# A change to a kernel

A Trainium2 kernel in Tile. Each change is traced through the code before it is run; then its result is given, and at the end why.

## The inputs

From the reference program:

~~~python
D_MODEL = 2048
BATCH = 1
SEQ = 256
DEPTH = 1
DEC_BATCH = 8
DEC_SEQ = 4
PAST_LEN = 2048
PAGE_SIZE = 128
N_META = 16
D_FF = 256 * ((8 * D_MODEL // 3 + 255) // 256)
W_POOL = D_MODEL // 2
W_SSM = D_MODEL // 2
POOL_WINDOWS = (2, 4, 8, 16)
N_POOL_GROUPS = len(POOL_WINDOWS)
POOL_GW = W_POOL // N_POOL_GROUPS
POOL_HIST = max(POOL_WINDOWS) - 1
SSM_GS = 16
N_SSM_GROUPS = W_SSM // SSM_GS
SSM_STATE = 64
W_IN = W_POOL + W_SSM + 2 * D_MODEL
RMS_EPS = 1e-6
kernel_name = "gated_pool_s5_macaron_decoder_step"
~~~

The reference program's inputs, by name, type and shape:

~~~text
x_prompt: float32 [1, 256, 2048]
x_sample: float32 [8, 4, 2048]
state_pool: float32 [1, 8, 15, 1024]
state_ssm_re: float32 [1, 8, 64, 64]
state_ssm_im: float32 [1, 8, 64, 64]
meta_tokens: float32 [16, 2048]
norm_ffn1: float32 [1, 2048]
ffn1_w_gate: float32 [1, 2048, 5632]
ffn1_w_up: float32 [1, 2048, 5632]
ffn1_w_down: float32 [1, 5632, 2048]
norm_mix: float32 [1, 2048]
w_in: float32 [1, 2048, 6144]
b_gate: float32 [1, 4096]
pool_w: float32 [1, 4, 256, 256]
pool_scale: float32 [1, 1024]
ssm_lambda_re: float32 [1, 64, 64]
ssm_lambda_im: float32 [1, 64, 64]
ssm_log_dt: float32 [1, 64]
ssm_b_re: float32 [1, 64, 64, 16]
ssm_b_im: float32 [1, 64, 64, 16]
ssm_c_re: float32 [1, 64, 16, 64]
ssm_c_im: float32 [1, 64, 16, 64]
ssm_d: float32 [1, 1024]
glu_w: float32 [1, 1024, 1024]
glu_b: float32 [1, 1024]
w_branch_a: float32 [1, 1024, 2048]
w_branch_b: float32 [1, 1024, 2048]
w_out: float32 [1, 2048, 2048]
norm_ffn2: float32 [1, 2048]
ffn2_w_gate: float32 [1, 2048, 5632]
ffn2_w_up: float32 [1, 2048, 5632]
ffn2_w_down: float32 [1, 5632, 2048]
final_norm: float32 [2048]
~~~

## The kernel

This version passes the check below. Parts that the changes do not touch are left out, as marked.

~~~python
import math
from contextlib import ExitStack
from itertools import chain
import concourse.bass as bass
import concourse.tile as tile
from concourse import mybir
from concourse.masks import make_identity
from concourse._compat import with_exitstack
F32 = mybir.dt.float32
F32R = mybir.dt.float32r
I32 = mybir.dt.int32
AF = mybir.ActivationFunctionType
ALU = mybir.AluOpType
PSUM = bass.MemoryType.PSUM
DRAM = bass.MemoryType.DRAM
P = 128
D = 2048
KD = D // P
DFF = 5632
NF = DFF // P
NMETA = 16
NPR = 256
NB = 8
NS = 4
NT = NMETA + NPR + NB * NS
NL = NT - NMETA
S0 = NMETA + NPR
EPS = 1e-6
FC = 4
KC = 4
AHEAD = 2
RAW = 4
SETRATE = 1.25
LOWUS, SHORTUS, LONGUS = 1.135, 3.186, 3.355
TIGHT = 0.0
WP = 1024
KW = WP // P
WT = 512
HIST = 15
WINDOWS = (2, 4, 8, 16)
NJ = 32
JB = 2
NA = S0 // 16
NTV = 16 + NA
NCON = NT + NTV + 2
DIRECT = (0, 1, 2, 3, 4, 5, 6,)
DEFER = (0, 1, 2,)
LATE = 8
STIR = 7
COLS = (0, 4, 1, 5, 2, 3, 6, 7)
MAGIC = 12582912.0
RSQRT_BITS = 1597463007.0 - 2147483648.0
VROWS = {"norm_ffn1": (0, 16), "norm_mix": (16, 16), "norm_ffn2": (32, 16), "final_norm": (48, 16),
         "b_gate": (64, 32), "pool_scale": (96, 8), "ssm_d": (104, 8), "glu_b": (112, 8)}
NVEC = 120
GC = 16
PKW = GC + NT + 512
def host_consts():
    import numpy as np
    c = np.zeros((P, NCON), np.float32)
    c[:, :NT] = 1.0
    c[:, 0] = 0.0
    c[:, S0:NT:NS] = 0.0
    c[:, NT:NT + 16] = np.arange(16)
    c[:, NT + 16:NT + NTV] = 16 * np.arange(NA)
    for a in range(2):
        c[:, NT + NTV + a] = np.arange(P) // 16 % 2 == a
    return {"consts": c}
class Ctx:
    pass
def nm(g, s):
    g.uid += 1
    return f"{s}_{g.uid}"
def weight_order():
    def cols(name, c0, kd):
        return [(name, k0, KC, c0) for k0 in range(0, kd, KC)]
    def ffn_order(i):
        out = []
        down = lambda c: [(f"ffn{i}_w_down", c * FC, FC, q * 256) for q in range(8)]
        for p in range(NF // 2):
            gate, up = cols(f"ffn{i}_w_gate", p * 256, KD), cols(f"ffn{i}_w_up", p * 256, KD)
            out += [c for pair in zip(gate, up) for c in pair] if i == 1 and p == 0 else gate + up
            if p >= 3 and p % 2 == 1:
                out += down((p - 3) // 2)
        if i == 1:
            return out + down(NF // FC - 1)
        out += [("ffn2_w_down", NF - FC, FC - 1, q * 256) for q in range(8)]
        return out + [("w_last", 0, KC, t * 256) for t in range(2)]
    out = ffn_order(1)
    for p in COLS:
        out += cols("w_in", p * 256, KD)
    out += [("pool_w", 0, 4, 0), ("pool_w", 4, 4, 0)]
    for p in range(KD // 2):
        out += cols("w_in", 2 * WP + p * 256, KD)
        out += cols("w_branch_a", p * 256, KW)
    for p in range(KD // 2):
        out += cols("w_in", 2 * WP + D + p * 256, KD)
    for p in range(KW // 2):
        out += cols("glu_w", p * 256, KW)
    for p in range(KD // 2):
        out += cols("w_branch_b", p * 256, KW)
    for p in range(KD // 2):
        out += cols("w_out", p * 256, KD)
    return out + ffn_order(2)
class Weights:
    def __init__(self, g, pool):
        self.g, self.pool = g, pool
        self.order = weight_order()
        self.raw, self.parts = {}, {}
        self.loaded = self.nhi = self.nlo = self.used = 0
    def load(self):
        if self.loaded >= len(self.order):
            return
        g, i = self.g, self.loaded
        name, k0, kn, c0 = self.order[i]
        src = g.I[name][c0 // 256, k0 // KC]
        self.raw[i] = self.pool.tile([P, KC, 256], F32, tag="raw", name=nm(g, "raw"), bufs=RAW)
        g.nc.sync.dma_start(self.raw[i][:, :kn], src[:, :kn])
        self.loaded += 1
    def parted(self, i, k, src=None, first=False):
        nc = self.g.nc
        src = self.raw[i][:, k] if src is None else src
        if k == 0:
            self.parts[i] = tuple(self.pool.tile([P, KC, 256], F32R, tag=x, name=nm(self.g, x), bufs=AHEAD + 2)
# ... lines 125 to 127 left out
        hi, lo = self.parts[i]
        (nc.vector.tensor_copy if first else nc.scalar.copy)(hi[:, k], src)
        nc.vector.tensor_tensor(lo[:, k], src, hi[:, k].bitcast(F32), ALU.subtract)
        if k == KC - 1:
            self.raw.pop(i, None)
    def high(self):
        i = self.nhi
        if i < len(self.order):
            hi = self.pool.tile([P, KC, 256], F32R, tag="whi", name=nm(self.g, "whi"), bufs=AHEAD + 2)
            kn = self.order[i][2]
            self.g.nc.scalar.copy(hi[:, :kn], self.raw[i][:, :kn])
            self.parts[i] = hi
            self.nhi += 1
    def low(self):
        i = self.nlo
        if i < len(self.order):
            raw, hi = self.raw.pop(i), self.parts[i]
            self.whole = getattr(self, "whole", [])[-1:] + [raw]
            lo = self.pool.tile([P, KC, 256], F32R, tag="wlo", name=nm(self.g, "wlo"), bufs=AHEAD + 2)
            kn = self.order[i][2]
            self.g.nc.vector.tensor_tensor(lo[:, :kn], raw[:, :kn], hi[:, :kn].bitcast(F32), ALU.subtract)
            self.parts[i] = hi, lo
            self.nlo += 1
    def take(self, *key):
        i = self.used
        assert self.order[i] == key and self.nlo > i, (self.order[i], key)
        self.used += 1
        return self.parts.pop(i)
def setup(ctx, tc, I):
    g = Ctx()
    nc = tc.nc
    g.tc, g.nc, g.I = tc, nc, I
    g.uid = 0
    g.after, g.pieces = [], []
    g.front, g.side, g.rate, g.owed, g.post = None, None, 0, 0.0, []
    g.dram = ctx.enter_context(tc.tile_pool(name="dram", bufs=1, space=DRAM))
    g.const = ctx.enter_context(tc.tile_pool(name="const", bufs=1))
    g.w = Weights(g, ctx.enter_context(tc.tile_pool(name="wpool", bufs=2)))
    g.act = ctx.enter_context(tc.tile_pool(name="act", bufs=1))
    g.parts = {"X": (g.act, 2 * KD)}
    g.psum = ctx.enter_context(tc.tile_pool(name="psum", bufs=4, space=PSUM))
    g.psaux = ctx.enter_context(tc.tile_pool(name="psaux", bufs=3, space=PSUM))
    g.pslong = ctx.enter_context(tc.tile_pool(name="pslong", bufs=1, space=PSUM))
    g.downs = 0
    g.ones = g.const.tile([P, P], F32, name="ones")
    nc.vector.memset(g.ones, 1.0)
    g.vec = g.const.tile([P, NVEC], F32, name="vec")
    return g
def tables(g):
    g.ident = g.const.tile([P, P], F32, name="ident")
    make_identity(g.nc, g.ident)
def masks(g):
    g.hc = g.const.tile([P, NCON], F32, name="hc")
    g.nc.sync.dma_start(g.hc, g.I["consts"])
def vcol(g, name, i):
    c = VROWS[name][0] + i
    return g.vec[:, c:c + 1]
def step(g):
    g.w.high()
    after, g.after = g.after, []
    for f in after:
        f()
    if g.pieces:
        cost, f = g.pieces.pop(0)
        if f is not None:
            f()
        g.owed -= cost
# ... lines 195 to 198 left out
    while g.owed >= 1.0:
        cost = ahead(g)
        if cost is None:
            g.owed = min(g.owed, 1.0)
            break
        g.owed -= cost
def ahead(g):
    for lane in ("front", "side"):
        gen = getattr(g, lane)
        cost = next(gen, None) if gen is not None else None
        if cost is not None:
            return cost
        setattr(g, lane, None)
def flush(g):
    post, g.post = g.post, []
    for f in post:
        f()
def later(g, n, f):
    g.after.append(f if n == 1 else lambda: later(g, n - 1, f))
def also(g, more):
    g.front = more if g.front is None else chain(g.front, more)
def drain(g):
    while ahead(g) is not None:
        pass
    while g.after:
        g.after.pop(0)()
    while g.pieces:
        f = g.pieces.pop(0)[1]
        if f is not None:
            f()
def mm3(g, ps, wh, wl, x, start, stop):
    mm = g.nc.tensor.matmul
    mm(ps, wh, x[0], start=start, stop=False)
    mm(ps, wh, x[1], start=False, stop=False)
    mm(ps, wl, x[0], start=False, stop=stop)
def warm(g, func, pool=None):
    t = (pool or g.act).tile([P, 16 if pool else 1], F32, tag="warm", name=nm(g, "warm"))
    g.nc.scalar.activation(t[:, :1], g.ones[:, :1], func)
def bank(g, name, aux=False, pool=None):
    return (pool or (g.psaux if aux else g.psum)).tile([P, 512], F32, tag="ps", name=nm(g, name))
def part(g, which, n):
    pool, bufs = g.parts[which]
    return pool.tile([P, NT], F32R, tag=which, name=nm(g, which), bufs=bufs)[:, :n]
def split(g, src, n, which, scale=None):
    nc = g.nc
    hi, lo = part(g, which, n), part(g, which, n)
    if scale is None:
        nc.scalar.copy(hi, src)
        nc.vector.tensor_tensor(lo, src, hi.bitcast(F32), ALU.subtract)
    else:
        nc.scalar.activation(hi, src, AF.Copy, scale=scale)
        nc.vector.scalar_tensor_tensor(lo, src, scale, hi.bitcast(F32), ALU.mult, ALU.subtract)
    return hi, lo
def splits(g, srcs, n, which):
    nc = g.nc
    out = [(part(g, which, n), part(g, which, n)) for _ in srcs]
    for (hi, lo), src in zip(out, srcs):
        nc.scalar.copy(hi, src)
    for (hi, lo), src in zip(out, srcs):
        nc.vector.tensor_tensor(lo, src, hi.bitcast(F32), ALU.subtract)
    return out
class Norm:
    def __init__(self, g, gain, n, which, long=False):
        self.g, self.gain, self.n, self.which, self.long = g, gain, n, which, long
        self.x = []
        self.acc = None
        self.sqs = []
        self.r = None
        self.toks = [(0, P), (P, P), (n - P, P)]
    def add(self, xts, squares=True, late=None, gain=None):
        g, n, nc = self.g, self.n, self.g.nc
        new = [(part(g, self.which, n), part(g, self.which, n)) for _ in xts]
        gain = [vcol(g, self.gain, len(self.x) + i) for i in range(len(xts))] if gain is None else [gain]
        for (hi, lo), xt, c in zip(new, xts, gain):
            nc.scalar.activation(hi, xt, AF.Copy, scale=c)
        if squares:
# ... lines 275 to 277 left out
        def low():
            for (hi, lo), xt, c in zip(new, xts, gain):
                nc.vector.scalar_tensor_tensor(lo, xt, c, hi.bitcast(F32), ALU.mult, ALU.subtract)
        if late is None:
            low()
        else:
            late.append(low)
        self.x.extend(new)
    def square(self, xt):
        g, n, nc = self.g, self.n, self.g.nc
        if self.acc is None:
            self.acc = g.act.tile([P, NT], F32, tag="acc", name=nm(g, "acc"))[:, :n]
            nc.scalar.activation(self.acc, xt, AF.Square)
        else:
            sq = g.act.tile([P, NT], F32, tag="sq", name=nm(g, "sq"), bufs=2)[:, :n]
            nc.scalar.activation(sq, xt, AF.Square)
            self.sqs.append(sq)
    def summed(self):
        for sq in self.sqs:
            self.g.nc.vector.tensor_tensor(self.acc, self.acc, sq, ALU.add)
        self.sqs.clear()
    def inverse(self):
        g, nc = self.g, self.g.nc
        y = g.act.tile([P, 3], F32, tag="rt", name=nm(g, "rt"))
        self.summed()
        ps = bank(g, "ss", aux=True)
        for i, (t0, tn) in enumerate(self.toks):
            nc.tensor.matmul(ps[:, 2 * i:2 * i + 2], self.acc[:, t0:t0 + tn], g.ones[:, :2], start=True, stop=True)
        rsqrt(g, y, ps[:, 0:6:2], [P, 3])
        return y
    def begin(self):
        self.y = self.inverse()
    def spread(self):
        g = self.g
        pr = bank(g, "rb", pool=g.pslong if self.long else g.psaux)
        for i, (t0, tn) in enumerate(self.toks):
            g.nc.tensor.transpose(pr[:, t0:t0 + tn], self.y[:tn, i:i + 1].to_broadcast([tn, P]), g.ident[:tn, :tn])
        return pr[:, :self.n]
    def finish(self):
        self.r = self.g.act.tile([P, NT], F32, tag="rs_y", name=nm(self.g, "rs_y"), bufs=1)[:, :self.n]
        self.g.nc.vector.tensor_copy(self.r, self.spread())
def rsqrt(g, y, src, shape):
    V = g.nc.vector
    v, h, t = (g.act.tile(shape, F32, tag=f"rv{i}", name=nm(g, "rv")) for i in range(3))
    q = g.act.tile(shape, I32, tag="rq", name=nm(g, "rq"))
    V.tensor_scalar(v, src, 1.0 / D, EPS, ALU.mult, ALU.add)
    V.tensor_scalar(h, src, 0.5 / D, 0.5 * EPS, ALU.mult, ALU.add)
    V.tensor_scalar(q, v.bitcast(I32), -0.5, RSQRT_BITS, ALU.mult, ALU.add)
    cur = q.bitcast(F32)
# ... lines 327 to 331 left out
def stir(g):
    ps = bank(g, "stir", aux=True)
    for _ in range(STIR):
        g.nc.tensor.matmul(ps[:, :P], g.ones, g.ones, start=True, stop=True)
def opening(g, norm, xc, pk, sqp):
    nc, x, src = g.nc, g.x, g.I["xt"]
    names = ("ffn1_w_gate", "ffn1_w_up")
    cut = GC + NT + 256
# ... lines 340 to 348 left out
    for h in range(2):
        nc.sync.dma_start(xc[1][:, 2 * h:2 * h + 2], src[1][:, 2 * h:2 * h + 2])
    g.w.load()
    nc.sync.dma_start(xc[2], src[2])
    g.w.load()
    nc.sync.dma_start(xc[3], src[3])
    tables(g)
    masks(g)
# ... lines 357 to 367 left out
    sums = sqp.tile([P, KC, NT], F32, name="sums")
    def squares(c):
        if c == 0:
            nc.scalar.activation(sums, xc[c], AF.Square)
            return
        sq = sqp.tile([P, KC, NT], F32, tag="sqs", name=nm(g, "sqs"))
        nc.scalar.activation(sq, xc[c], AF.Square)
        nc.vector.tensor_tensor(sums, sums, sq, ALU.add)
        if c == KD // KC - 1:
            nc.vector.tensor_tensor(sums[:, :2], sums[:, :2], sums[:, 2:], ALU.add)
            norm.acc = sums[:, 0]
            nc.vector.tensor_tensor(norm.acc, sums[:, 0], sums[:, 1], ALU.add)
    def mms0(ws):
        for w, y in ((0, 0), (0, 1), (1, 0)):
            for u in range(2):
                for f in range(2):
                    fs = slice(f * P, (f + 1) * P)
                    nc.tensor.matmul(pss[u][f], ws[u][w][:, 0, fs], norm.x[0][y], start=w == y == 0, stop=False)
    def mms(c, u, ws, kk):
        for f in range(2):
            fs = slice(f * P, (f + 1) * P)
            k = c * KC + kk
            mm3(g, pss[u][f], ws[u][0][:, kk, fs], ws[u][1][:, kk, fs], norm.x[k], k == 0, k == KD - 1)
# ... lines 391 to 418 left out
    return pss, squares
def proj(g, name, c0, xs, n, kd, before=None, aux=False):
    ps = [bank(g, "pj", aux=aux)[:, :n] for _ in range(2)]
    for k0 in range(0, kd, KC):
# ... lines 423 to 432 left out
def ffn(g, pool, norm, i, hpart, done, opened=None, last=False):
# ... lines 434 to 436 left out
    held = []
    def gate_up(p):
        gs = []
        def gated():
            if norm.r is None:
                norm.finish()
            for ps in pg:
                t = pool.tile([P, NT], F32, tag="gs", name=nm(g, "gs"), bufs=2)[:, :n]
                nc.vector.tensor_tensor(t, ps, norm.r, ALU.mult)
                nc.scalar.activation(t, t, AF.Silu)
                gs.append(t)
        def upped():
            us = [pool.tile([P, NT], F32, tag="us", name=nm(g, "us"), bufs=2)[:, :n] for _ in range(2)]
            for f in range(2):
                nc.vector.tensor_tensor(us[f], pu[f], norm.r, ALU.mult)
            for f in range(2):
                if last and p == NF // 2 - 1 and f:
                    nc.vector.scalar_tensor_tensor(us[f], us[f], 0.5, gs[f], ALU.mult, ALU.mult)
                else:
                    nc.vector.tensor_tensor(us[f], us[f], gs[f], ALU.mult)
            final[:] = us[1:]
            h.extend(splits(g, us, n, hpart))
# ... lines 459 to 464 left out
            def before(c):
                if c == 0:
                    opened[1](KD // KC - 1)
                if c == 1:
                    g.post.append(norm.begin)
                if c == 2:
                    g.post.append(held[0])
# ... lines 472 to 481 left out
    def added(m, ps):
        xm = g.x[m][:, NT - n:]
        nc.vector.scalar_tensor_tensor(xm, ps, 0.5, xm, ALU.mult, ALU.add)
    def down(c):
        for q in range(8):
            wh, wl = g.w.take(f"ffn{i}_w_down", c * FC, FC, q * 256)
            pss = []
            def out(dds, m=q * 2, pss=pss):
                for dd in dds:
                    added(m + dd, pss[dd])
                if c == nchunk - 1:
                    done([m + dd for dd in dds])
            for dd in range(2):
                ds_ = slice(dd * P, (dd + 1) * P)
                ps = bank(g, "dn", pool=g.pslong if g.downs % 5 == 4 else None)[:, :n]
                g.downs += 1
                pss.append(ps)
# ... lines 499 to 502 left out
    for p in range(NF // 2):
        gate_up(p)
        if p >= 3 and p % 2 == 1:
            down((p - 3) // 2)
    if last:
        return h, final[0], added
    down(nchunk - 1)
def dexp(g, pool, dst, src):
    nc = g.nc
    shape = [P, NJ]
    a, n, q, rd = (pool.tile(shape, F32, tag=f"ex{i}", name=nm(g, "ex")) for i in range(4))
    ni = pool.tile(shape, I32, tag="exi", name=nm(g, "exi"))
    nc.vector.tensor_scalar(a, src, -100.0, 89.0, ALU.max, ALU.min)
    nc.vector.tensor_scalar(n, a, 1.4426950408889634, MAGIC, ALU.mult, ALU.add)
    nc.vector.tensor_scalar(n, n, MAGIC, -127.0, ALU.subtract, ALU.max)
# ... lines 518 to 528 left out
def ssm_setup(g):
    nc, I, tc = g.nc, g.I, g.tc
    V = nc.vector
    tt, ts_, stt = V.tensor_tensor, V.tensor_scalar, V.scalar_tensor_tensor
    C = g.const
    g.rdec = C.tile([P, NJ], F32, name="rdec")
    g.ah = C.tile([P, 2, NB, NJ], F32, name="ah")
    g.esc = [g.dram.tile([P, 3, JB, NT], F32, name=f"esc{b}") for b in range(NJ // JB)]
    g.bsc = [g.dram.tile([2, 32, 4, 2 * P], F32R, name=f"bsc{i}") for i in range(KW)]
    g.usc = [g.dram.tile([2, P, NT], F32R, name=f"usc{i}") for i in range(KW)]
    g.crs = g.dram.tile([4, 2, 2, KW, 64], F32, name="crs")
    g.csc = g.dram.tile([KW, P, 3 * P], F32, name="csc")
    tv = g.hc[:, NT:NT + NTV]
    with ExitStack() as cs_:
        sp = cs_.enter_context(tc.tile_pool(name="ssmset", bufs=1))
        T = lambda name, shape, **k: sp.tile(shape, F32, name=nm(g, name), tag=name, **k)
# ... lines 545 to 569 left out
        sp = c1.enter_context(tc.tile_pool(name="ssmtab", bufs=1))
        T = lambda name, shape, **k: sp.tile(shape, F32, name=nm(g, name), tag=name, **k)
        Tr, Ti = T("Tr", [P, NJ, NTV]), T("Ti", [P, NJ, NTV])
        HJ = NJ // 2
        for hf in range(2):
            js = slice(hf * HJ, (hf + 1) * HJ)
            sh = [P, HJ, NTV]
            u, v, n4, y2, c_ = (T(f"q{i}", sh) for i in range(5))
# ... lines 578 to 622 left out
        for b in range(NJ // JB):
# ... lines 624 to 626 left out
            er, es, ed = ee[:, 0], ee[:, 1], ee[:, 2]
            for e, x0, y0, x1, y1, op in ((er, Tr, Tr, Ti, Ti, ALU.subtract), (e0, Tr, Ti, Ti, Tr, ALU.add)):
                for jj in range(JB):
                    j = b * JB + jj
                    lo3 = lambda t: t[:, j, 0:16].unsqueeze(1).to_broadcast(s3)
                    hi3 = lambda t: t[:, j, 16:NTV].unsqueeze(2).to_broadcast(s3)
                    f3 = lambda t: t[:, jj, :S0].rearrange("p (a b) -> p a b", b=16)
                    tt(f3(e), hi3(x0), lo3(y0), ALU.mult)
                    tt(f3(t2), hi3(x1), lo3(y1), ALU.mult)
                    yield 1
                tt(e[:, :, :S0], e[:, :, :S0], t2[:, :, :S0], op)
# ... lines 638 to 665 left out
        sp = cs_.enter_context(tc.tile_pool(name="ssmmat", bufs=1))
        T = lambda name, shape, **k: sp.tile(shape, F32, name=nm(g, name), tag=name, **k)
# ... lines 668 to 670 left out
        SB = [P, KW, 64]
        bb = [T(f"bb{i}", SB) for i in range(2)]
        for i, name in enumerate(("ssm_b_re", "ssm_b_im")):
            nc.gpsimd.dma_start(bb[i], I[name])
        ps = bank(g, "ct", aux=True)
        for i, c in enumerate((cr, ci)):
            nc.tensor.transpose(ps[:NJ, i * P:(i + 1) * P], c, g.ident)
# ... lines 678 to 683 left out
        for q in range(4):
            for a in range(2):
                r0 = 32 * q + 16 * a
                src = g.crs[q, a].rearrange("i m p -> (i m p)").unsqueeze(0).to_broadcast([16, 2 * KW * 64])
                nc.gpsimd.dma_start(crb[r0:r0 + 16].rearrange("r i m p -> r (i m p)"), src)
        for _ in range(5):
            yield 1
# ... lines 691 to 712 left out
        yield 1
        cs = [T("q0", [P, KW, 4, 16])] + [T(f"bb{i}", [P, KW, 4, 16]) for i in range(2)]
        for i, name in enumerate(("ssm_c_im", "ssm_c_re")):
            nc.gpsimd.dma_start(cs[2 - i], I[name])
        for _ in range(4):
            yield 1
        tt(cs[0], cs[1], cs[2], ALU.subtract)
        yield 1
        cx = T("cx", [P, KW, 3, 4, 2, 16])
        nc.gpsimd.memset(cx, 0.0)
        yield 1
        for i in range(3):
            for a in range(2):
                rows = slice(a * 64, (a + 1) * 64)
                ts_(cx[rows, :, i, :, a], cs[i][rows], -1.0 if i == 1 else 1.0, None, ALU.mult)
                yield 1
        nc.gpsimd.dma_start(g.csc.rearrange("m p x -> p m x"), cx.rearrange("p m i q a c -> p m (i q a c)"))
        hi, lo = (sp.tile([P, KW, 2, 2, 64], F32R, name=nm(g, x), tag=x) for x in ("bhi", "blo"))
# ... lines 731 to 743 left out
INTO = (4, 7, 10, 13)
class Scan:
    def __init__(self, g, sp):
        self.g, self.sp = g, sp
        self.st = g.mix.tile([P, 2, NB + 1, NJ], F32, name="states")
        self.u = []
        self.sparts = []
        self.bs, self.cs, self.yps = {}, {}, {}
    def held(self, ps):
        u = self.sp.tile([P, NT], F32, name=nm(self.g, "u"))
        self.g.nc.scalar.copy(u, ps)
        return u
    def input(self, ps, r, u=None):
        u = self.sp.tile([P, NT], F32, name=nm(self.g, "u")) if u is None else u
        self.g.nc.vector.tensor_tensor(u, ps, r, ALU.mult)
        self.g.owed -= 0.38
        self.u.append(u)
        if len(self.u) == 1:
            self.stored(0)
            self.stacked(0)
    def load(self, sb):
        g = self.g
        ee = self.sp.tile([P, 3, JB, NT], F32, tag="ee", name=nm(g, "ee"), bufs=2)
        g.nc.gpsimd.dma_start(ee, g.esc[sb])
        return dict(ee=ee)
    def matrices(self, i, ins=True, outs=True):
        g = self.g
        if ins:
            bs = self.bs[i] = self.sp.tile([96, 4, 2 * P], F32R, tag="bs", name=nm(g, "bs"), bufs=1)
            for n, k in enumerate((0, 0, 1)):
                g.nc.gpsimd.dma_start(bs[32 * n:32 * n + 32], g.bsc[i][k])
        if outs:
            self.cs[i] = self.sp.tile([P, 3, P], F32, tag="cs", name=nm(g, "cs"), bufs=2)
            g.nc.gpsimd.dma_start(self.cs[i].rearrange("p i s -> p (i s)"), g.csc[i])
    def stored(self, i):
        g, nc = self.g, self.g.nc
        hi = self.sp.tile([P, NT], F32R, tag="uhi", name=nm(g, "uhi"), bufs=1)
        lo = self.sp.tile([P, NT], F32R, tag="ulo", name=nm(g, "ulo"), bufs=1)
        nc.scalar.copy(hi, self.u[i])
        nc.vector.tensor_tensor(lo, self.u[i], hi.bitcast(F32), ALU.subtract)
        g.owed -= 0.39
        for k, u in enumerate((hi, lo)):
            nc.gpsimd.dma_start(g.usc[i][k], u)
    def stacked(self, i):
        g, nc = self.g, self.g.nc
        self.up = self.sp.tile([96, 4, NT], F32R, tag="us", name=nm(g, "us"), bufs=1)
        for n, k in enumerate((0, 1, 0)):
            nc.gpsimd.dma_start(self.up[32 * n:32 * n + 32], g.usc[i][k].rearrange("(q r) t -> r q t", q=4))
    def into(self, i, pair, ri, half, long=False):
        g = self.g
        if "row" not in pair[half]:
            pair[half]["row"] = self.sp.tile([P, 3, JB, NT], F32, tag="row", name=nm(g, "row"), bufs=4)
        row = pair[half]["row"][:, 1 + ri]
        for jj in range(JB):
            q = half * JB + jj
            ps = bank(g, "bu", aux=True, pool=g.pslong if long and jj else None)[:, :NT]
            g.nc.tensor.matmul(ps, self.bs[i][:, q, ri * P:(ri + 1) * P], self.up[:, q], start=True, stop=True)
            g.after.append(lambda jj=jj, ps=ps: g.nc.scalar.copy(row[:, jj], ps))
            g.owed += 0.14
    def outof(self, i, pair):
        g = self.g
        self.yps[i] = bank(g, "yps", pool=g.pslong)[:, :NL]
        c = self.cs[i].rearrange("p i (q c) -> p i q c", c=32)
        used = (2, 1) if i in DIRECT else (2, 1, 0)
        g.owed += 0.54 * len(used)
        for k, h in enumerate(used):
            for half, s in enumerate(pair):
                for jj in range(JB):
                    q = half * JB + jj
                    g.nc.tensor.matmul(self.yps[i][q * 32:q * 32 + 32], c[:, h, q], s["row"][:, h, jj, NMETA:],
                                       start=k == 0, stop=k == len(used) - 1)
    def act(self, i):
        g, nc = self.g, self.g.nc
        y = g.act.tile([P, NT], F32, tag="acc", name=nm(g, "gy"))[:, :NL]
        w = g.act.tile([P, NT], F32, tag="gw", name=nm(g, "gw"))[:, :NL]
        stt = nc.vector.scalar_tensor_tensor
        hi, lo = self.kept[i] if i < KW - 2 else (part(g, "Y", NL), part(g, "Y", NL))
        self.sparts.append((hi, lo))
        scale = 2.0 * 0.044715 * math.sqrt(2.0 / math.pi)
        return [(0.41, lambda: stt(y, self.u[i][:, NMETA:], vcol(g, "ssm_d", i), self.yps[i], ALU.mult, ALU.add)),
                (0, None),
                (0, lambda: nc.scalar.activation(w, y, AF.Square)),
                (0.37, lambda: stt(w, w, 1.0 / 0.044715, y, ALU.add, ALU.mult)),
                (0, None),
                (0, lambda: nc.scalar.activation(w, w, AF.Sigmoid, scale=scale)),
                (0.37, lambda: nc.vector.tensor_tensor(y, y, w, ALU.mult)),
                (0, None),
                (0, lambda: nc.scalar.copy(hi, y)),
                (0.37, lambda: nc.vector.tensor_tensor(lo, y, hi.bitcast(F32), ALU.subtract))]
    def rows(self, sb, s):
        g, nc = self.g, self.g.nc
        tt = nc.vector.tensor_tensor
        ee, row = s["ee"], s["row"]
        js = slice(sb * JB, (sb + 1) * JB)
        d0 = self.sp.tile([P, JB, NT], F32, tag="d0", name=nm(g, "d0"), bufs=1)
        fl = lambda x: x.rearrange("p j t -> p (j t)")
        flat = lambda x: x.rearrange("p k j t -> p k (j t)")
        one, two = row[:, 0], row[:, 1:3]
        both = lambda x: x.unsqueeze(1).to_broadcast([P, 2] + list(x.shape[1:]))
        def decays():
            for jj in range(JB):
                j = sb * JB + jj
                nc.scalar.activation(d0[:, jj], g.hc[:, :NT], AF.Copy, scale=g.rdec[:, j:j + 1])
        def turned():
            decays()
            tt(flat(two), both(fl(one)), flat(two), ALU.subtract)
            new = two[:, :, :, S0::NS]
            tt(new, new, g.ah[:, :, :, js].rearrange("p r b j -> p r j b"), ALU.add)
        def scan(k):
            x = fl(row[:, k])
            nc.vector.tensor_tensor_scan(x, fl(d0), x, 0.0, ALU.mult, ALU.add)
        def back():
            x, e = (y.rearrange("p k j t -> p (k j) t")[:, :, NMETA:] for y in (row, ee))
            tt(x, x, e, ALU.mult)
        st = self.st[:, :, :, js].rearrange("p r k j -> p r j k")
        def states():
            tt(st, both(one[:, :, S0 - 1::NS]), two[:, :, :, S0 - 1::NS], ALU.subtract)
        def direct():
            x = two[:, :, :, NMETA:]
            tt(x, x, both(one[:, :, NMETA:]), ALU.subtract)
            copy = lambda: nc.scalar.activation(st, two[:, :, :, S0 - 1::NS], AF.Copy, scale=-1.0)
            g.after.append(lambda: g.after.append(copy))
        last = (1.33, direct) if sb * JB // 4 in DIRECT else (0.14, states)
        return [(0.70, lambda: tt(fl(one), fl(two[:, 0]), fl(two[:, 1]), ALU.add)),
                (1.97, lambda: tt(row.rearrange("p k j t -> p (k j t)"), row.rearrange("p k j t -> p (k j t)"),
                                  ee.rearrange("p k j t -> p (k j t)"), ALU.mult)),
                (1.59, turned),
                (1.335, lambda: scan(2)),
                (1.335, lambda: scan(1)),
                (0.70, lambda: tt(one[:, :, NMETA:], two[:, 1, :, NMETA:], two[:, 0, :, NMETA:], ALU.add)),
                (1.88, back),
                last]
    def first(self):
        self.matrices(0)
        self.pair = [self.load(0), self.load(1)]
    def begin(self, c):
        if c == 0:
            self.stored(1)
            return
        if c < 3:
            for h in range(4 // JB):
                self.into(0, self.pair, 2 - c, h, bool(h))
        else:
            self.stacked(1)
            self.matrices(1, outs=False)
    def run(self):
        half = 4 // JB
        nb = NJ // JB
        pair = self.pair
        done = None
        for i in range(KW):
            nxt = [{} for _ in range(half)]
            for h in range(half):
                sb = i * half + h
                rows = self.rows(sb, pair[h])
                if sb >= 1 and sb + 1 < nb:
                    new = self.load(sb + 1)
                    (nxt[0] if h else pair[1])["ee"] = new["ee"]
                for n, (cost, row) in enumerate(rows):
                    row()
                    at = h * len(rows) + n
                    if at == 2 and done is not None:
                        self.outof(i - 1, done)
                        self.g.pieces += self.act(i - 1)
                    if at == 5 and i + 1 < KW:
                        self.matrices(i + 1, ins=False)
                    if i + 1 < KW and at in INTO:
                        k = INTO.index(at)
                        self.into(i + 1, nxt, 1 - k % 2, k // 2)
                    if at == 1 and i + 2 < KW:
                        self.stored(i + 2)
                    if at == 14 and i + 2 < KW:
                        self.stacked(i + 2)
                        self.matrices(i + 2, outs=False)
                    yield cost
            done, pair = pair, nxt
        for _ in range(2):
            yield 2.0
        self.outof(KW - 1, done)
        self.g.pieces += self.act(KW - 1)
    def store(self, O):
        for ri in range(2):
            self.g.nc.gpsimd.dma_start(O[4 + ri], self.st[:, ri].rearrange("p k j -> p (k j)"))
class Pool:
    def __init__(self, g, O):
        self.g, self.O = g, O
        pool, bufs = g.parts["Y"]
        T = lambda: pool.tile([P, NT], F32, tag="Y", name=nm(g, "pt"), bufs=bufs)
        self.u, self.d = [T(), T()], T()
        self.s = [T(), T()]
        LE = HIST + NS
        cut = lambda t, k: t[:, k * NB * LE:(k + 1) * NB * LE].rearrange("p (b t) -> p b t", t=LE)
        self.both = [T(), T()]
        self.ends = [[cut(t, 0), cut(t, 1)] for t in self.both]
        t2 = T()
        self.f = [cut(t2, 0), cut(t2, 1)]
        self.free = self.s + [self.d, t2, self.both[0]] + self.u + [self.both[1]]
        self.parts = [(part(g, "Y", NL), part(g, "Y", NL)) for _ in range(KW)]
        self.LE = LE
    def fetch(self, p):
        self.g.nc.gpsimd.dma_start(self.both[p % 2][:, :2 * NB * self.LE], self.g.I["state_pool"][p])
    def run(self, p, pss, norm, out):
        g, nc, e = self.g, self.g.nc, self.ends[p % 2]
        if norm.r is None:
            norm.finish()
        for u, ps in zip(self.u, pss):
            nc.vector.tensor_tensor(u, ps, norm.r, ALU.mult)
        for u, end in zip(self.u, e):
            nc.scalar.copy(end[:, :, HIST:], u[:, S0:].rearrange("p (b s) -> p b s", s=NS))
        yield 0.77
# ... lines 954 to 977 left out
    def keep(self, p):
        dma, O = self.g.nc.gpsimd.dma_start, self.O
        for f in range(2):
            dma(O[2][2 * p + f], self.u[f][:, S0 - HIST:S0])
        dma(O[3][p], self.both[p % 2][:, :2 * NB * self.LE])
def mixer(g, norm, O, ps0):
    nc = g.nc
    live = [(a[:, NMETA:], b[:, NMETA:]) for a, b in norm.x]
    msc = [g.dram.tile([P, NL], F32, name=f"msc{m}") for m in range(KD)]
    gsc = [g.dram.tile([P, NL], F32, name=f"gsc{m}") for m in range(KD)]
    zsc = {m: g.dram.tile([P, NL], F32, name=f"zsc{m}") for p in DEFER for m in (2 * p, 2 * p + 1)}
    merged = []
    Z = lambda: g.act.tile([P, NT], F32, tag="sq", name=nm(g, "z"), bufs=2)
    with ExitStack() as cm:
        g.mix = cm.enter_context(g.tc.tile_pool(name="mix", bufs=1))
        with ExitStack() as cs:
            sp = cs.enter_context(g.tc.tile_pool(name="scan", bufs=1))
# ... lines 995 to 1016 left out
            def mixed():
                for q in range(4):
# ... lines 1019 to 1023 left out
                    for f in range(2):
                        ps = bank(g, "pw")[:, :NL]
                        for k in range(2):
                            fs = slice(f * P, (f + 1) * P)
                            kk = 2 * (q % 2) + k
                            mm3(g, ps, wh[:, kk, fs], wl[:, kk, fs], dparts[2 * q + k], k == 0, k == 1)
# ... lines 1030 to 1043 left out
            T = lambda: g.parts["Y"][0].tile([P, NT], F32, tag="Y", name=nm(g, "za"), bufs=2 * KD)[:, :NL]
            spare = [(T(), T()) for _ in range(2)]
            for p in range(KD // 2):
                pg = proj(g, "w_in", 2 * WP + p * 256, live, NL, KD)
                zs = spare[p % 2]
                def gate(p=p, pg=pg, zs=zs):
                    for f in range(2):
                        nc.scalar.copy(zs[f], pg[f])
                    if p in DEFER:
                        later(g, 1, lambda: [nc.sync.dma_start(zsc[2 * p + f], zs[f]) for f in range(2)])
                        return
                    def scaled():
                        for z in zs:
                            nc.vector.tensor_tensor(z, z, norm.r[:, NMETA:], ALU.mult)
                            g.owed -= 0.37
                    later(g, 1, scaled)
                    later(g, 3, lambda: [nc.scalar.activation(z, z, AF.Sigmoid, bias=vcol(g, "b_gate", 2 * p + f))
                                         for f, z in enumerate(zs)])
# ... lines 1062 to 1070 left out
                    def product():
                        for f in range(2):
                            nc.vector.tensor_tensor(zs[f], t[f], zs[f], ALU.mult)
                            g.owed -= 0.37
# ... lines 1075 to 1079 left out
                def gated(p=p, pg=pg):
                    for f in range(2):
                        z = Z()[:, :NL]
                        nc.scalar.copy(z, pg[f])
                        nc.sync.dma_start(gsc[2 * p + f], z)
# ... lines 1085 to 1087 left out
        mixb = cm.enter_context(g.tc.tile_pool(name="mixb", bufs=1))
        scan.store(O)
        s2, held = [], {}
        for p in DEFER:
            T = lambda name: mixb.tile([P, NL], F32, name=nm(g, name))
# ... lines 1093 to 1096 left out
        def gates(p):
            for f, (z, t) in enumerate(held[p]):
                nc.vector.tensor_tensor(z, z, norm.r[:, NMETA:], ALU.mult)
                nc.scalar.activation(z, z, AF.Sigmoid, bias=vcol(g, "b_gate", 2 * p + f))
            later(g, 1, lambda: [nc.vector.tensor_tensor(t, t, z, ALU.mult) for z, t in held[p]])
        for n, p in enumerate(DEFER):
            later(g, 2 + n, lambda p=p: gates(p))
        for p in range(KW // 2):
            ps = proj(g, "glu_w", p * 256, scan.sparts, NL, KW)
            def glu(p=p, ps=ps):
                z, y = [Z()[:, :NL] for _ in range(2)], [mixb.tile([P, NL], F32, tag="y", name=nm(g, "y"), bufs=2) for _ in range(2)]
                for f in range(2):
                    m = 2 * p + f
                    hi, lo = scan.sparts[m]
                    nc.scalar.activation(z[f], ps[f], AF.Sigmoid, bias=vcol(g, "glu_b", m))
                    nc.vector.tensor_tensor(y[f], hi.bitcast(F32), lo.bitcast(F32), ALU.add)
                for f in range(2):
                    nc.vector.tensor_tensor(y[f], y[f], z[f], ALU.mult)
                s2.extend(splits(g, y, NL, "Y"))
            g.post.append(glu)
        for p in range(KD // 2):
            T = lambda name: mixb.tile([P, NL], F32, tag=name, name=nm(g, name), bufs=4)
            zm = []
            for f in range(2):
                z, ma = T("zb"), held[p][f][1] if p in held else T("ma")
                nc.gpsimd.dma_start(z, gsc[2 * p + f])
                if p not in held:
                    nc.gpsimd.dma_start(ma, msc[2 * p + f])
                zm.append((z, ma))
            def opened(p=p, zm=zm):
                for f, (z, _) in enumerate(zm):
                    nc.vector.tensor_tensor(z, z, norm.r[:, NMETA:], ALU.mult)
                    nc.scalar.activation(z, z, AF.Sigmoid, bias=vcol(g, "b_gate", KD + 2 * p + f))
            g.post.append(opened)
            ps = proj(g, "w_branch_b", p * 256, s2, NL, KW)
            def merge(ps=ps, zm=zm):
                for f, (z, ma) in enumerate(zm):
                    nc.vector.tensor_tensor(z, ps[f], z, ALU.mult)
                    nc.vector.tensor_tensor(z, z, ma, ALU.add)
                merged.extend(splits(g, [z for z, _ in zm], NL, "X"))
# ... lines 1137 to 1139 left out
class Final:
    def __init__(self, g, ctx, O):
        self.g, self.O = g, O
        nc, I = g.nc, g.I
        yp = self.yp = ctx.enter_context(g.tc.tile_pool(name="yout", bufs=1))
        T = lambda name, shape, dt=F32: yp.tile(shape, dt, name=nm(g, name))
        self.ys = [T("y", [P, D]) for _ in range(2)] + [T("y", [P, WT])]
        self.gain, self.gain4 = T("gain", [P, D]), T("gain4", [P, WT])
        nc.gpsimd.dma_start(self.gain, I["gains"].to_broadcast([P, D]))
        for b in range(4):
            nc.gpsimd.dma_start(self.gain4[b * 32:b * 32 + 32], I["gains"][:, b * WT:(b + 1) * WT].to_broadcast([32, WT]))
# ... lines 1151 to 1157 left out
    def turn(self, t, m, ps):
        x = self.g.x[m][:, NMETA + t * P:NMETA + (t + 1) * P] if t < 2 else self.xs[:, m].rearrange("p b t -> p (b t)")
        self.g.nc.tensor.matmul(ps[:, m % 4 * P:(m % 4 + 1) * P], x, self.g.ident, start=m % 4 == 0, stop=False,
                                is_transpose=True)
    def last(self, t, b, ps, h, ws):
        mm = self.g.nc.tensor.matmul
        flat = lambda w: w[:, 2 * (b % 2):2 * (b % 2) + 2].rearrange("p k c -> p (k c)")
        hh, hl = (x[:, t * P:(t + 1) * P] for x in h)
        wh, wl = (flat(w) for w in ws[b // 2])
        mm(ps, hh, wh, start=False, stop=False)
        mm(ps, hl, wh, start=False, stop=False)
        mm(ps, hh, wl, start=False, stop=True)
    def lasts(self, ps, u):
        for b in range(4):
            w = self.g.w.whole[b // 2][:, 2 * (b % 2):2 * (b % 2) + 2].rearrange("p k c -> p (k c)")
            self.g.nc.tensor.matmul(ps[b * 32:b * 32 + 32], u[:, 2 * P:NL], w, start=False, stop=True)
    def cols(self, b, n=1):
        return slice(b * WT, (b + n) * WT)
    def squares(self, t, b, ps):
        self.g.nc.scalar.activation(self.junk, ps, AF.Square, accum_out=self.ss[:, t, b:b + 1])
    def weighted(self, t, b, ps):
        cs = self.cols(b)
        self.g.nc.vector.tensor_tensor(self.ys[t][:, cs], ps, self.gain[:, cs], ALU.mult)
    def inverse(self, src, between=None):
        g, V = self.g, self.g.nc.vector
        h, s, x, y0, y = (self.yp.tile([P, 1], F32, name=nm(g, name)) for name in ("h", "sq", "x", "ya", "yb"))
        g.nc.scalar.activation(s, src, AF.Sqrt, bias=self.eps, scale=1.0 / D)
        V.tensor_scalar(h, src, -0.5 / D, -0.5 * EPS, ALU.mult, ALU.add)
        if between is not None:
            between()
        V.reciprocal(y0, s)
        V.tensor_scalar(x, y0, y0, h, ALU.mult, ALU.mult)
        V.tensor_scalar(y, x, 1.5, y0, ALU.add, ALU.mult)
        return y
    def root(self, t, between=None):
        s = self.yp.tile([P, 1], F32, name=nm(self.g, "s"))
        self.g.nc.vector.tensor_reduce(s, self.ss[:, t], axis=mybir.AxisListType.X, op=ALU.add)
        return self.inverse(s, between)
    def scaled(self, t, b, r, eng):
        y = self.ys[t][:, self.cols(b)]
        if eng is self.g.nc.scalar:
            eng.activation(y, y, AF.Copy, scale=r)
        else:
            eng.tensor_scalar(y, y, r, None, ALU.mult)
    def send(self, t, b):
        cs = self.cols(b, 2)
        self.g.nc.sync.dma_start(self.O[0][0, t * P:(t + 1) * P, cs], self.ys[t][:, cs])
    def run(self, h, u, add):
        g, nc = self.g, self.g.nc
        def added(m, ps):
            add(m, ps)
            nc.gpsimd.tensor_copy(self.xs[:, m % 4, m // 4], g.x[m][:, S0:])
        x0 = None
        hl = h[NF - 1]
        for q in range(8):
            wh, wl = g.w.take("ffn2_w_down", NF - FC, FC - 1, q * 256)
            if q == 2:
                x0 = [bank(g, "o0") for _ in range(4)]
            pss = []
            for dd in range(2):
                ds_ = slice(dd * P, (dd + 1) * P)
                ps = bank(g, "dn", aux=True, pool=g.pslong if (2 * q + dd) % 4 == 3 else None)[:, :NL]
                pss.append(ps)
                for kk in range(FC - 1):
                    mm3(g, ps, wh[:, kk, ds_], wl[:, kk, ds_], h[NF - FC + kk], kk == 0, kk == FC - 2)
                if dd == 0 and q >= 3 and q % 2:
                    for m in range(2 * q - 6, 2 * q - 2):
                        self.turn(0, m, x0[m // 4])
                if q == 7:
                    if dd == 0:
                        flush(g)
                    added(2 * q + dd, ps)
            step(g)
            if q < 7:
                g.post.append(lambda q=q, pss=pss: [added(2 * q + dd, pss[dd]) for dd in range(2)])
            if q == 0:
                g.post.append(lambda: warm(g, AF.Sqrt))
        ws = [g.w.take("w_last", 0, KC, t * 256) for t in range(2)]
        for b in range(4):
            if b == 3:
                for m in range(12, KD):
                    self.turn(0, m, x0[3])
            self.last(0, b, x0[b], hl, ws)
            self.squares(0, b, x0[b])
            self.weighted(0, b, x0[b])
        r = self.root(0)
        for b in (2, 3):
            self.scaled(0, b, r, nc.vector)
        self.send(0, 2)
        x1 = [bank(g, "o1", aux=True, pool=g.pslong if b == 3 else None) for b in range(4)]
        for b in range(4):
            for m in range(4 * b, 4 * b + 4):
                self.turn(1, m, x1[b])
            self.last(1, b, x1[b], hl, ws)
            self.squares(1, b, x1[b])
            if b < 2:
                self.weighted(1, b, x1[b])
            if b == 1:
                self.scaled(0, 0, r, nc.gpsimd)
                self.scaled(0, 1, r, nc.scalar)
                self.send(0, 0)
        x2 = bank(g, "o2")
        for j in range(4):
            self.turn(2, j, x2)
        self.lasts(x2, u)
        r = self.root(1, lambda: self.weighted(1, 2, x1[2]))
        self.squares(2, 0, x2)
        tot = bank(g, "ss")
        nc.tensor.matmul(tot[:, :2], self.fold, self.ss[:, 2, :2], start=True, stop=True)
        cs = self.cols(3)
        nc.vector.scalar_tensor_tensor(self.ys[1][:, cs], x1[3], r, self.gain[:, cs], ALU.mult, ALU.mult)
        r1 = r
        self.scaled(1, 2, r1, nc.scalar)
        self.scaled(1, 0, r1, nc.gpsimd)
        self.send(1, 2)
        r = self.inverse(tot[:, :1])
        self.scaled(1, 1, r1, nc.scalar)
        self.send(1, 0)
        nc.vector.scalar_tensor_tensor(self.ys[2], x2, r, self.gain4, ALU.mult, ALU.mult)
        dst = self.O[1].rearrange("b s d -> (b s) d")
        for b in range(4):
            eng = nc.scalar if b % 2 else nc.sync
            eng.dma_start(dst[:, self.cols(b)], self.ys[2][b * 32:b * 32 + 32])
def body(ctx, tc, I, O):
    ctx.enter_context(tc.manual_schedule())
    g = setup(ctx, tc, I)
    nc = g.nc
    n1 = Norm(g, "norm_ffn1", NT, "X", long=True)
    n2 = Norm(g, "norm_mix", NT, "X")
    xsc = [g.dram.tile([P, NL], F32, name=f"xsc{m}") for m in range(KD)]
    with ExitStack() as c1:
        xpool = c1.enter_context(tc.tile_pool(name="xp1", bufs=1))
        fpool = c1.enter_context(tc.tile_pool(name="ffn1", bufs=1))
        g.parts["H"] = (fpool, 4 * FC)
        pk = xpool.tile([P, KC, PKW], F32, name="pk")
        xc = [pk[:, :, GC:GC + NT]] + [xpool.tile([P, KC, NT], F32, name=f"xc{c}") for c in range(1, KD // KC)]
        g.x = [xc[m // KC][:, m % KC] for m in range(KD)]
        sqs = ExitStack()
        sqp = sqs.enter_context(tc.tile_pool(name="sqs", bufs=1))
        opened = opening(g, n1, xc, pk, sqp)
        def started():
            sqs.close()
            g.side, g.rate = ssm_setup(g), SETRATE
        late = []
        def done(ms):
            n2.add([g.x[k] for k in ms], late=late if ms[0] >= LATE else None)
            for k in ms:
                nc.gpsimd.dma_start(xsc[k], g.x[k][:, NMETA:])
        g.started = started
        ffn(g, fpool, n1, 1, "H", done, opened)
        flush(g)
        drain(g)
# ... lines 1310 to 1312 left out
    ypool = ctx.enter_context(tc.tile_pool(name="acty", bufs=1))
    g.parts["Y"] = (ypool, 2 * KD)
    merged = mixer(g, n2, O, ps0)
    with ExitStack() as c2:
        xpool = c2.enter_context(tc.tile_pool(name="xp2", bufs=1))
        fpool = c2.enter_context(tc.tile_pool(name="ffn2", bufs=1))
        n3 = Norm(g, "norm_ffn2", NL, "Y")
        g.x = [xpool.tile([P, NT], F32, tag="x", name=f"xx{m}", bufs=KD) for m in range(KD)]
# ... lines 1321 to 1325 left out
            def out(p=p, ps=ps):
                xs = [g.x[2 * p + f][:, NMETA:] for f in range(2)]
                for f in range(2):
                    nc.vector.tensor_tensor(xs[f], ps[f], xs[f], ALU.add)
                n3.add(xs)
# ... lines 1331 to 1333 left out
INS = ["ffn1_w_gate", "ffn1_w_up", "ffn1_w_down", "w_in", "pool_w",
       "ssm_b_re", "ssm_b_im", "ssm_c_re", "ssm_c_im", "glu_w", "w_branch_a", "w_branch_b", "w_out", "ffn2_w_gate", "ffn2_w_up", "ffn2_w_down"]
OUTS = [(1, NPR, D), (NB, NS, D), (KW, P, HIST), (KW // 2, P, 2 * NB * (HIST + NS)), (P, (NB + 1) * NJ), (P, (NB + 1) * NJ)]
def laid_out(outs):
    import numpy as np
    y, ys, pp, ps, *st = (np.asarray(o) for o in outs)
    pp = pp.reshape(WP, HIST).T[None, None]
    ps = ps.reshape(KW // 2, P, 2, NB, HIST + NS)[..., NS:].transpose(3, 4, 0, 2, 1).reshape(1, NB, HIST, WP)
    st = [s.reshape(2, 64, NB + 1, NJ).transpose(2, 3, 0, 1).reshape(NB + 1, 64, 64) for s in st]
    outs = [y, ys, pp, ps] + [s[None, None, 0] for s in st] + [s[None, 1:] for s in st]
    return tuple(np.ascontiguousarray(o) for o in outs)
def kernel(**inputs):
# ... lines 1346 to 1384 left out
    I = {n: nc.dram_tensor(f"in_{n}", a.shape, mybir.dt.from_np(a.dtype), kind="ExternalInput").ap()
         for n, a in arrays.items()}
    O = [nc.dram_tensor(f"out_{i}", s, F32, kind="ExternalOutput").ap() for i, s in enumerate(OUTS)]
# ... lines 1388 to 1392 left out
~~~

## The check

Each version is built for the chip and then run in the instruction-level simulator with its race detector on. The run must end, and the outputs must be finite and agree with the reference within bounds. A version can fail by a data race, a semaphore race, a deadlock, NaN or inf, wrong values, a read of memory that it has not written, or a refusal by the build. The simulator fills memory that was never written with NaN and refuses most reads of bytes that still belong to an earlier tile. Tile gives a tile its slot at its first write; tiles of one tag take their slots in the order in which the code first writes them, while other ready work may be reordered; a deadlock over slots is found when the kernel is built.

## Change 1, to the kernel above

~~~diff
--- before.py
+++ after.py
@@ -43,7 +43,7 @@
 NA = S0 // 16
 NTV = 16 + NA
 NCON = NT + NTV + 2
-DIRECT = (0, 1, 2, 3, 4, 5, 6,)
+DIRECT = (0, 1, 2, 3, 4, 5, 6, 7)
 DEFER = (0, 1, 2,)
 LATE = 8
 STIR = 7
@@ -802,7 +802,7 @@
             g.owed += 0.14
     def outof(self, i, pair):
         g = self.g
-        self.yps[i] = bank(g, "yps", pool=g.pslong)[:, :NL]
+        self.yps[i] = bank(g, "yps", aux=i == KW - 1, pool=None if i == KW - 1 else g.pslong)[:, :NL]
         c = self.cs[i].rearrange("p i (q c) -> p i q c", c=32)
         used = (2, 1) if i in DIRECT else (2, 1, 0)
         g.owed += 0.54 * len(used)
@@ -902,7 +902,7 @@
                 for n, (cost, row) in enumerate(rows):
                     row()
                     at = h * len(rows) + n
-                    if at == 2 and done is not None:
+                    if at == 2 and done is not None and i < KW - 1:
                         self.outof(i - 1, done)
                         self.g.pieces += self.act(i - 1)
                     if at == 5 and i + 1 < KW:
@@ -916,11 +916,14 @@
                         self.stacked(i + 2)
                         self.matrices(i + 2, outs=False)
                     yield cost
-            done, pair = pair, nxt
+            if i < KW - 1:
+                done, pair = pair, nxt
         for _ in range(2):
             yield 2.0
-        self.outof(KW - 1, done)
-        self.g.pieces += self.act(KW - 1)
+        self.outof(KW - 2, done)
+        self.outof(KW - 1, pair)
+        a, b = self.act(KW - 2), self.act(KW - 1)
+        self.g.pieces += [x for two in zip(a, b) for x in two]
     def store(self, O):
         for ri in range(2):
             self.g.nc.gpsimd.dma_start(O[4 + ri], self.st[:, ri].rearrange("p k j -> p (k j)"))
@@ -1178,27 +1181,28 @@
     def weighted(self, t, b, ps):
         cs = self.cols(b)
         self.g.nc.vector.tensor_tensor(self.ys[t][:, cs], ps, self.gain[:, cs], ALU.mult)
-    def inverse(self, src, between=None):
+    def inverse(self, src):
         g, V = self.g, self.g.nc.vector
         h, s, x, y0, y = (self.yp.tile([P, 1], F32, name=nm(g, name)) for name in ("h", "sq", "x", "ya", "yb"))
         g.nc.scalar.activation(s, src, AF.Sqrt, bias=self.eps, scale=1.0 / D)
         V.tensor_scalar(h, src, -0.5 / D, -0.5 * EPS, ALU.mult, ALU.add)
-        if between is not None:
-            between()
         V.reciprocal(y0, s)
         V.tensor_scalar(x, y0, y0, h, ALU.mult, ALU.mult)
         V.tensor_scalar(y, x, 1.5, y0, ALU.add, ALU.mult)
         return y
-    def root(self, t, between=None):
+    def root(self, t):
         s = self.yp.tile([P, 1], F32, name=nm(self.g, "s"))
         self.g.nc.vector.tensor_reduce(s, self.ss[:, t], axis=mybir.AxisListType.X, op=ALU.add)
-        return self.inverse(s, between)
+        return self.inverse(s)
     def scaled(self, t, b, r, eng):
         y = self.ys[t][:, self.cols(b)]
         if eng is self.g.nc.scalar:
             eng.activation(y, y, AF.Copy, scale=r)
         else:
             eng.tensor_scalar(y, y, r, None, ALU.mult)
+    def both(self, t, ps, r):
+        cs = self.cols(3)
+        self.g.nc.vector.scalar_tensor_tensor(self.ys[t][:, cs], ps, r, self.gain[:, cs], ALU.mult, ALU.mult)
     def send(self, t, b):
         cs = self.cols(b, 2)
         self.g.nc.sync.dma_start(self.O[0][0, t * P:(t + 1) * P, cs], self.ys[t][:, cs])
@@ -1239,10 +1243,11 @@
                     self.turn(0, m, x0[3])
             self.last(0, b, x0[b], hl, ws)
             self.squares(0, b, x0[b])
-            self.weighted(0, b, x0[b])
+            if b < 3:
+                self.weighted(0, b, x0[b])
         r = self.root(0)
-        for b in (2, 3):
-            self.scaled(0, b, r, nc.vector)
+        self.both(0, x0[3], r)
+        self.scaled(0, 2, r, nc.vector)
         self.send(0, 2)
         x1 = [bank(g, "o1", aux=True, pool=g.pslong if b == 3 else None) for b in range(4)]
         for b in range(4):
@@ -1250,7 +1255,7 @@
                 self.turn(1, m, x1[b])
             self.last(1, b, x1[b], hl, ws)
             self.squares(1, b, x1[b])
-            if b < 2:
+            if b < 3:
                 self.weighted(1, b, x1[b])
             if b == 1:
                 self.scaled(0, 0, r, nc.gpsimd)
@@ -1260,19 +1265,17 @@
         for j in range(4):
             self.turn(2, j, x2)
         self.lasts(x2, u)
-        r = self.root(1, lambda: self.weighted(1, 2, x1[2]))
+        r = self.root(1)
         self.squares(2, 0, x2)
         tot = bank(g, "ss")
         nc.tensor.matmul(tot[:, :2], self.fold, self.ss[:, 2, :2], start=True, stop=True)
-        cs = self.cols(3)
-        nc.vector.scalar_tensor_tensor(self.ys[1][:, cs], x1[3], r, self.gain[:, cs], ALU.mult, ALU.mult)
-        r1 = r
-        self.scaled(1, 2, r1, nc.scalar)
-        self.scaled(1, 0, r1, nc.gpsimd)
+        self.scaled(1, 0, r, nc.gpsimd)
+        self.both(1, x1[3], r)
+        self.scaled(1, 2, r, nc.scalar)
         self.send(1, 2)
+        self.scaled(1, 1, r, nc.vector)
+        self.send(1, 0)
         r = self.inverse(tot[:, :1])
-        self.scaled(1, 1, r1, nc.scalar)
-        self.send(1, 0)
         nc.vector.scalar_tensor_tensor(self.ys[2], x2, r, self.gain4, ALU.mult, ALU.mult)
         dst = self.O[1].rearrange("b s d -> (b s) d")
         for b in range(4):
~~~

### Trace

1. The hunks in order.
- `DIRECT` gains 7. This touches `rows` (`last`) and `outof` (`used`) for i = 7, with row planes 1 and 2, `st` and `cs[7]`.
- `outof`: the bank for i = 7 moves from `pslong` to `psaux`, tag "ps".
- `run`: `outof(6)` and `act(6)` leave at == 2 of i = 7. `done, pair` no longer rotate after i = 7.
- `run` tail: `outof(6)` and `outof(7)` are issued together, and the pieces of `act(6)` and `act(7)` are zipped. This touches tags "acc", "gw", "Y", "row" and "cs".
- `Final.inverse` and `root` lose `between`; `both` is new and writes columns 1536:2048 of `ys[t]`.
- `Final.run`: `weighted` for (0,3) becomes `both`; `weighted(1,2)` moves into the loop; `scaled(1,1)` moves to Vector, and the scales and sends are reordered.

2. `DIRECT`, i = 7. For sb = 14 and 15, `sb * JB // 4` is 28//4 = 7 and 30//4 = 7, so both blocks choose `direct`. It forms `two - one` over `NMETA:`, which is the sum that `used = (2, 1)` needs. `copy` with scale -1 restores `one - two` for `st`. The choice agrees in `rows` and `outof`. `copy` reaches `g.after` two levels deep, and the two trailing `yield 2.0` follow. The lines between the scan's end and `scan.store(O)` are partly left out, so the exact point where the copy runs is not judged here.

3. Loop variables of `run`. At i = 0, `done` is None and after it `done` = pair 0. At i = 3, at == 2 issues `outof(2, done)` and afterwards `done` = pair 3. At i = 6, at == 2 issues `outof(5)`, then `done` = pair 6 and `pair` = pair 7. At i = 7 the condition `i < KW - 1` is false twice, so nothing is issued and nothing rotates. The tail therefore calls `outof(6, pair 6)` and `outof(7, pair 7)`: each index meets its own rows.

4. Can four rows and two `cs` tiles live at once? "row" has `bufs=4`. Pair 7 takes two slots from `into(7, ...)` at i = 6, at = 4 and 10, after `outof(5)` at at = 2 has issued the last reads of pair 5. Pairs 6 and 7 fill exactly four slots, and i = 7 creates none because `i + 1 < KW` is false. "cs" has `bufs=2`: `cs[7]` is loaded at i = 6, at = 5, after the last use of `cs[5]`. Two live tiles fit two slots.

5. PSUM. `yps[6]` holds the single `pslong` slot. `yps[7]` uses `aux=True, pool=None`, so `bank` picks `g.psaux` with three slots. They are distinct banks and [P, 512] F32 is 2 KiB, one bank. The matmul groups write quadrant q of their own bank, with `start` on k == 0 as before. `yps[7]` does not need the slot of `yps[6]`.

6. The zipped pieces. Each call of `act` evaluates
`y = g.act.tile([P, NT], F32, tag="acc", name=nm(g, "gy"))[:, :NL]` and
`w = g.act.tile([P, NT], F32, tag="gw", name=nm(g, "gw"))[:, :NL]`.
Neither gives `bufs`. The pool is `tc.tile_pool(name="act", bufs=1)`. Are there two slots for two live y tiles? There is one slot for "acc" and one for "gw".

7. Order of the list `[x for two in zip(a, b) for x in two]`, ten pieces each:
- piece 0: `stt(y6, u[6], ..., yps[6])`, first write of y6, takes the "acc" slot
- piece 1: `stt(y7, u[7], ..., yps[7])`, first write of y7, needs the same slot
- pieces 2, 3: None
- pieces 4, 5: Square of y6 into w6, Square of y7 into w7
- pieces 6, 7: Vector `stt` on w6 and w7
- pieces 10, 11: Sigmoid
- pieces 12, 13: `y * w` on Vector
- pieces 16, 17: `scalar.copy(hi, y)`
- piece 18: `tensor_tensor(lo6, y6, hi6, subtract)`, the last read of y6
- piece 19: the same for y7.

8. Could the pieces be reordered so that y6 finishes before piece 1? `step` does `g.pieces.pop(0)` and `drain` pops in order as well. `body` enters `tc.manual_schedule()`. Pieces 1, 12 and 18 are all on Vector, and the Trainium skill's PSUM page says that the Vector queue is strict FIFO. Piece 1 can start only once y6 is released, which needs pieces 4, 6, 12, 16 and 18. Pieces 12 and 18 stand behind piece 1 on the same queue. That closes a cycle: piece 1 waits for piece 18, and piece 18 waits behind piece 1.

9. Does the old order share this trouble? There all ten pieces of `act(6)` came before those of `act(7)`, so the last read of y6 preceded the first write of y7 and one slot was enough. The zip is what makes the two lifetimes overlap. "gw" has the same shape: w7 is first written at piece 5, while w6 is read until piece 12, which gives a second cycle.

10. Tag "Y": the parts for 6 and 7 come from `part(g, "Y", NL)` with `bufs` = 2*KD = 32. First writes go hi6, hi7, lo6, lo7. If four slots are then free, no lifetime within these four has to end for another to begin, and this pair adds no cycle of its own.

11. `Final`, t = 0. Columns 0 to 2 of `ys[0]` are written by `weighted`, and column 3 by `both(0, x0[3], r)` from one PSUM input, an SBUF gain and a [P, 1] scalar, legal on Vector. `scaled(0, 2)` precedes `send(0, 2)`, which covers columns 2 and 3. Blocks 0 and 1 are scaled by GpSimd and Scalar, both on SBUF, before `send(0, 0)`.

12. `Final`, t = 1. `weighted` covers b = 0, 1, 2 and `both(1, x1[3], r)` covers b = 3. `r` is still the root of t = 1 for all of these, since `r = self.inverse(tot[:, :1])` now comes after them. Blocks 2 and 3 are complete before `send(1, 2)`, blocks 0 and 1 before `send(1, 0)`. `x2` and `tot` reuse `psum` slots of x0, whose readers (`squares`, `weighted`, `both`) are all issued earlier. No caller still passes `between`.

13. Weighing. The final section, the row buffers and the banks hold. The certain fault is the interleaving of two `act` bodies over single-slot tags "acc" and "gw": the second y's first write waits for a release that lies behind it on Vector. It depends on no timing, and the slot allocation should find it when the kernel is built. The forecast is a deadlock over slots.

Verdict before the run: it deadlocks (chance of passing: 4 in 100).

### Result

The version deadlocked.

~~~text
DeadlockException: Deadlock detected!
Tile gy_2126_14433 (needed by I-14474, InstTensorScalarPtr from kernel.py::823) is waiting for a slot of tag 'acc' of pool 'act' (bufs=1); all of that tag's slots are held by gy_2122_14429.
Tile raw_2154_14581 (needed by I-14582, InstDMACopy from kernel.py::118) is waiting for a slot of tag 'raw' of pool 'wpool' (bufs=4); all of that tag's slots are held by raw_2116_14379, raw_2119_14409, raw_2132_14466, raw_2151_14547.
If the tiles on a line above must be live at the same time, raise bufs= for their tag or give some of them another tag.
  line 1391, in kernel: with tile.TileContext(nc) as tc, ExitStack() as ctx:
~~~

## Trying a fix

Steps 6 to 9 found it: `gy_2126` is y7, whose first write at line 823 waits for the one "acc" slot held by `gy_2122`, y6. The zipped w7 and w6 would meet likewise in "gw". The "raw" line, with four holders, is likely a consequence.

~~~diff
--- before.py
+++ after.py
@@ -815,6 +815,6 @@
     def act(self, i):
         g, nc = self.g, self.g.nc
-        y = g.act.tile([P, NT], F32, tag="acc", name=nm(g, "gy"))[:, :NL]
-        w = g.act.tile([P, NT], F32, tag="gw", name=nm(g, "gw"))[:, :NL]
+        y = g.act.tile([P, NT], F32, tag="gw" if i == KW - 1 else "acc", name=nm(g, "gy"))[:, :NL]
+        w = self.u[i][:, NMETA:]
         stt = nc.vector.scalar_tensor_tensor
         hi, lo = self.kept[i] if i < KW - 2 else (part(g, "Y", NL), part(g, "Y", NL))
~~~

y6 stays in "acc" and y7 takes the "gw" slot. Each w overwrites its own `u[i]` after the first piece has read it; `stored(i)` was issued earlier. Both slot cycles vanish, the zip stays, and no SBUF is added. The risk is a left-out late reader of `u`, or pieces running after the "scan" pool closes. The latter is unlikely, since `glu_w` needs all of `sparts` right afterwards. A fault hidden in the tail or `Final` remains possible. Chance of passing: 85 in 100.

The patched version passed the check.

The patched version passed in the simulator and was not run on a chip. The patch cures the fault and keeps the zip: y of i = 7 moves to "gw", and each w reuses its own `u[i]`. It gives up `u[i]` after the first piece. The pass bears out the guesses about left-out readers of `u` and the closing of the "scan" pool. For i below 6, moving w was not needed. For i = 6 it was, since y7 takes the one "gw" slot at piece 1, before w6 is first written at piece 4. No run tested either part alone.

## Why change 1 failed

The deciding rule is one slot per tag: `act` names no `bufs`, and its pool is opened with `bufs=1`. A second tile of such a tag can be written only after the last use of the first. Before the change, all pieces of `act(6)` were queued ahead of those of `act(7)`, and both `step` and `drain` pop in order, so the two lifetimes never met.

On a chip. The build stops while the instructions are being ordered, so no program exists and nothing reaches a chip.

The trace in hindsight. The forecast was right. Steps 6 to 8 decided it, and they hold: single slots for "acc" and "gw", piece 1 before piece 18, and in-order popping. Step 9's second cycle, on "gw", is not named by the message. The patched version keeps the two chains interleaved but gives them separate tiles. Its pass also settles for the simulator the doubts about `direct` for i = 7, four "row" tiles, `yps` in `psaux` and the reordered `Final`. Step 2 left the point where `copy` runs open, since those lines are partly left out.

To carry over. When a change interleaves two instances of an in-order chain of pieces, check every tag that both instances allocate. With `bufs=1`, the second instance's first write waits for the first instance's last use, so neither that use nor anything it depends on may stand behind the waiting write.
